# A change to a kernel

A Trainium2 kernel in raw Bass. Each change is traced through the code before it is run; then its result is given, and at the end why.

## The inputs

From the reference program:

~~~python
D_MODEL = 1024
BATCH = 1
SEQ = 256
DEPTH = 2
N_A_LAYERS = DEPTH // 2
N_B_LAYERS = DEPTH - N_A_LAYERS
A_HEADS = 4
A_QK_DIM = D_MODEL // 2 // A_HEADS
A_V_DIM = D_MODEL // A_HEADS
A_CHUNK = 64
GATE_SOFTCAP = 15.0
A_IN_DIM = 2 * A_HEADS * A_QK_DIM + 2 * A_HEADS * A_V_DIM + 2 * A_HEADS
B_GROUPS = ((128, 1), (512, 4), (2048, 16))
N_GROUPS = len(B_GROUPS)
B_HEAD_DIM = 64
B_HEADS = D_MODEL // B_HEAD_DIM
B_BLOCK = 128
REL_BUCKETS = 32
REL_MAX_DIST = 2048
D_FF = 2816
CONV_WIDTH = 3
EPS = 1e-6
kernel_name = "yoco_mlstm_dilated_attn_convffn"
_drawn_inputs = setup_inputs
def setup_inputs(seed: int = 0) -> dict:
    key = jax.random.key(seed)
    ks = jax.random.split(key, 20)
    f32 = jnp.float32
    nrm = lambda k, s, sc: jax.random.normal(k, s, f32) * sc
    att_w = N_GROUPS * B_HEADS * B_HEAD_DIM
    return {
        "x": nrm(ks[0], (BATCH, SEQ, D_MODEL), 1.0),
        "a_norm_g": 1.0 + nrm(ks[1], (N_A_LAYERS, D_MODEL), 0.02),
        "a_w_in": nrm(ks[2], (N_A_LAYERS, D_MODEL, A_IN_DIM), D_MODEL ** -0.5),
        "a_b_if": jnp.concatenate([nrm(ks[3], (N_A_LAYERS, A_HEADS), 0.1),
                                   3.0 + 3.0 * jax.random.uniform(ks[4], (N_A_LAYERS, A_HEADS), f32)], axis=-1),
        "a_hnorm_g": 1.0 + nrm(ks[5], (N_A_LAYERS, A_HEADS, A_V_DIM), 0.02),
        "a_w_out": nrm(ks[6], (N_A_LAYERS, A_HEADS * A_V_DIM, D_MODEL), (A_HEADS * A_V_DIM) ** -0.5),
        "kv_norm_g": 1.0 + nrm(ks[7], (D_MODEL,), 0.02),
        "w_kv": nrm(ks[8], (D_MODEL, 2 * att_w), D_MODEL ** -0.5),
        "b_norm_g": 1.0 + nrm(ks[9], (N_B_LAYERS, D_MODEL), 0.02),
        "b_w_q": nrm(ks[10], (N_B_LAYERS, D_MODEL, att_w), D_MODEL ** -0.5),
        "b_w_out": nrm(ks[11], (N_B_LAYERS, B_HEADS * B_HEAD_DIM, D_MODEL), (B_HEADS * B_HEAD_DIM) ** -0.5),
        "rel_bias": nrm(ks[12], (REL_BUCKETS, N_GROUPS * B_HEADS), 0.5),
        "f_norm_g": 1.0 + nrm(ks[13], (DEPTH, D_MODEL), 0.02),
        "f_w_up": nrm(ks[14], (DEPTH, D_MODEL, 2 * D_FF), D_MODEL ** -0.5),
        "f_conv_w": nrm(ks[15], (DEPTH, CONV_WIDTH, 2 * D_FF), CONV_WIDTH ** -0.5),
        "f_conv_b": nrm(ks[16], (DEPTH, 2 * D_FF), 0.01),
        "f_w_down": nrm(ks[17], (DEPTH, D_FF, D_MODEL), D_FF ** -0.5),
        "final_norm_g": 1.0 + nrm(ks[18], (D_MODEL,), 0.02),
    }
def setup_inputs(seed=0):
    import zlib
    import numpy as np
    out = dict(_drawn_inputs(seed))
    spreads = {}
    factors = {'a_hnorm_g': 4.619,
     'kv_norm_g': 8.0,
     'b_norm_g': 8.0,
     'f_norm_g': 2.861,
     'f_conv_b': 5.929,
     'final_norm_g': 2.901}
    for name, (base, spread) in spreads.items():
        noise = np.random.default_rng([zlib.crc32(name.encode()), seed]).standard_normal(out[name].shape)
        drawn = base * np.exp(spread * noise) if base else spread * noise
        out[name] = __import__('jax').numpy.asarray(drawn.astype(out[name].dtype))
    for name, factor in factors.items():
        out[name] = (out[name] * factor).astype(out[name].dtype)
    return out
~~~

## The kernel

This version passes the check below. Parts that the changes do not touch are left out, as marked.

~~~python
from contextlib import ExitStack
import concourse.bass as bass
import numpy as np
from concourse import mybir
P = 128
D = 1024
S = 256
KD = D // P
NT = S // P
CW = 256
SLOT = KD * CW
RING = 3
AH, DK, DV = 4, 128, 256
FF = 2816
KF = FF // P
PAIRS = FF // CW
NG, BH, DH = 3, 16, 64
HB = CW // DH
NHB = BH // HB
EPS = 1e-6
CAP = 15.0
BUCKETS, MAXD = 32, 2048
GROUPS = ((128, 1), (512, 4), (2048, 16))
DIST = 384
MASKED = -1e30
DOWN_K = ((0, 8), (8, 16), (16, 22))
U_IN, U_AOUT = 0, 12
U_UP0, U_DOWN0 = 16, 38
U_QKV, U_BOUT = 50, 86
U_UP1, U_DOWN1 = 90, 112
U_END = 124
T_IN, T_AOUT = U_IN, U_AOUT
T_UP0, T_DOWN0 = 16, 38
T_QKV, T_BOUT = 42, 78
T_UP1, T_DOWN1 = 82, 104
E_UP0, E_QKV, E_UP1, E_END = 24, 68, 140, 184
WARM = 18
PIECE = 2
SHARE = 7
OB0, OB1 = ((4, 5), (0, 1), (2, 3), (4, 5)), ((0, 1), (2, 3), (4, 5), (0, 1))
HEAD_K = 6
Y_POOL = 5
FB = (2, 3, 0, 1)
V_A, V_KV, V_B, V_F0, V_F1, V_FIN, V_HN = range(0, 56, 8)
V_CONV = 56
V_END = V_CONV + 2 * 4 * 2 * KF
BODY = (("q", 1), ("k", 1), ("q", 2), ("k", 2), ("v", 0), ("v", 1), ("v", 2), ("q", 0), ("k", 0))
U_BODY = 52
F32 = mybir.dt.float32
F32R = mybir.dt.float32r
ALU = mybir.AluOpType
ACT = mybir.ActivationFunctionType
def distance_tables():
    dist = 255 - np.arange(DIST)
    exact = BUCKETS // 2
    d = np.maximum(dist, 0)
    ratio = np.log(np.maximum(d, 1) / exact) / np.log(MAXD / exact)
    large = np.minimum(exact + (ratio * (BUCKETS - exact)).astype(np.int64), BUCKETS - 1)
    bucket = np.where(d < exact, d, large)
    onehot = (bucket[None, :] == np.arange(BUCKETS)[:, None]).astype(np.float32)
    mask = np.stack([np.where((dist >= 0) & (dist % dil == 0) & (dist <= win), 0.0, MASKED)
                     for win, dil in GROUPS]).astype(np.float32)
    group = np.repeat(np.eye(NG, dtype=np.float32), BH, axis=1)
    return onehot, mask, group
def build(nc, xT, vectors, b_if, a_w_in, a_w_out, w_kv, b_w_q, b_w_out, rel_bias, f_w_up,
          f_w_down, onehot, mask, group, out):
    ctx = ExitStack()
    with ctx:
        sems = {}
        def sem(name):
            sems[name] = ctx.enter_context(nc.semaphore(name))
            return sems[name]
        at = [(int(nc.sbuf_base) + 63) // 64 * 64]
        def place(name, shape, dt=F32, arena=None):
            cur = at if arena is None else arena
            n = 4
            for s in shape[1:]:
                n *= s
            t = nc.alloc_sbuf_tensor_at(name, shape, dt, offset=cur[0])
            cur[0] += (n + 63) // 64 * 64
            return t
# ... lines 82 to 84 left out
        X = place("X", [P, KD, S])
# ... lines 86 to 92 left out
        rstd = place("rstd", [P, S + NT])
# ... lines 94 to 98 left out
        ar = [base]
# ... lines 100 to 128 left out
        EE = place("EE", [P, AH, 384], F32, ar)
        SD = place("SD", [P, AH, 384], F32, ar)
        EB = place("EB", [P, AH, S], F32, ar)
        den = place("den", [P, AH, S], F32, ar)
        assert ar[0] <= nc.sbuf_usable_end, ar[0]
        hroot = place("hroot", [P, AH, S], F32, [qk_at])
        hrs = place("hrs", [P, AH, S], F32, [qk_at + AH * S * 4])
        ar = [base]
        hs = place("hs", [P, KF, 2, S], F32R, ar)
        cb = place("cb", [P, 4, S], F32, ar)
        ar = [base]
        QT = place("QT", [P, NG, 2, S], F32, ar)
        KT = place("KT", [P, NG, 2, S], F32, ar)
        Vh = place("Vh", [P, NT, NG, CW], F32R, ar)
        Vl = place("Vl", [P, NT, NG, CW], F32R, ar)
        PTh = place("PTh", [P, HB, NG, 3, P], F32R, ar)
        PTl = place("PTl", [P, HB, NG, 3, P], F32R, ar)
        Bi = place("Bi", [P, 2, NG, S], F32, ar)
        SB = place("SB", [P, 2, NG * S], F32, ar)
        aTs = place("aTs", [P, KD, 2, S], F32R, ar)
        nmx = place("nmx", [P, 2 * HB], F32, ar)
        mxx = place("mxx", [P, 2 * HB], F32, ar)
        lsum = place("lsum", [P, 2 * HB], F32, ar)
        linv = place("linv", [P, 2 * HB], F32, ar)
        carry = place("carry", [P, 2], F32, ar)
        assert ar[0] <= nc.sbuf_usable_end, ar[0]
        ar = [base]
        Y = place("Y", [P, KD, S], F32, ar)
        assert at[0] <= nc.sbuf_usable_end
        bank = [ctx.enter_context(nc.psum_tensor(f"bank{b}", [P, 512], F32)) for b in range(3)]
        two = [ctx.enter_context(nc.psum_tensor(f"banks{b}", [P, 1024], F32)) for b in (34, 56)]
        bank += [two[0][:, 0:512], two[0][:, 512:1024], two[1][:, 0:512], two[1][:, 512:1024]]
        bank.append(ctx.enter_context(nc.psum_tensor("bank7", [P, 512], F32)))
        gb = bank[7][:, :].rearrange("p (c t) -> p c t", c=2)
        hb_ = bank[6][:, :].rearrange("p (c t) -> p c t", c=2)
        def sq(q):
            return sqf[:, :] if q == 8 * 5 - 1 else bank[6 + q % 2][:, 0:S]
        bvd = nc.dram_tensor("bias_by_distance", (NG * BH, DIST), F32, kind="Internal")
# ... lines 167 to 197 left out
                                                   sem("dmax_done"), sem("dinv_done"))
        num_done, hm_done, hsq_done = sem("num_done"), sem("hm_done"), sem("hsq_done")
        hss_done, hroot_done, hrs_done = sem("hss_done"), sem("hroot_done"), sem("hrs_done")
        sig_done, hn_done, hg_done = sem("sig_done"), sem("hn_done"), sem("hg_done")
        mhi_done, mlo_done = sem("mhi_done"), sem("mlo_done")
        t1_done, cA_done, cB_done = sem("t1_done"), sem("cA_done"), sem("cB_done")
        silu_done, mul_done = sem("silu_done"), sem("mul_done")
        hhi_done, hlo_done = sem("hhi_done"), sem("hlo_done")
        sc_done, smax_done, nmx_done = sem("sc_done"), sem("smax_done"), sem("nmx_done")
        exp_done, linv_done, p_done = sem("exp_done"), sem("linv_done"), sem("p_done")
        tr_done, pthi_done, ptlo_done = sem("tr_done"), sem("pthi_done"), sem("ptlo_done")
        vhi_done, pv_done = sem("vhi_done"), sem("pv_done")
        ahi_done, alo_done = sem("ahi_done"), sem("alo_done")
        yg_done = sem("yg_done")
        yn_done, yp_done = sem("yn_done"), sem("yp_done")
        block = ctx.enter_context(nc.Block())
        def rnd(n, i=0, step=0):
            return n // RING + i * (step // RING) if step else n // RING
        def ge(eng, s, v):
            if not (isinstance(v, int) and v <= 0):
                eng.wait_ge(s, v)
        def col(c):
            return vcols[:, c:c + 1]
        def head_out(hb, h, part):
            rows = slice((h % 2) * DH, (h % 2 + 1) * DH)
            dst = aTs[rows, bass.ds(hb * 2 + h // 2, 1), part, :]\
                .rearrange("p a (b t) -> p (a b) t", b=NT)
            src = bank[(7, 4)[h // 2]][rows, (h % 2) * S:(h % 2 + 1) * S]\
                .rearrange("p (b t) -> p b t", b=NT)[:, :, ::-1]
            return dst, src
        def n_v(n):
            last, j = divmod(n - U_BODY, 27)
            return last * 18 + 2 * (j - 4)
        def in_bank(t):
            return 5 if t == 3 else t % 3
        def qkv_bank(u, c, prologue):
            return 5 if prologue and 2 * u + c == 3 else (2 * u + c) % 3
        def conv_col(layer, tap, ch):
            return vcols[:, bass.ds(ch + (V_CONV + (4 * layer + tap) * 2 * KF), 1)]
        @block.sync
        def _(sp):
            def load(n, i, step, src, nk):
                s = n % RING
                if n >= RING:
                    sp.wait_ge(lo_done[s], rnd(n, i, step))
                sp.dma_start(raw[s][:, 0:nk * CW].rearrange("p (k c) -> p k c", c=CW),
                             src).then_inc(raw_in[s], 16)
            def cols(w, c):
                return w.rearrange("(k p) n -> p k n", p=P)[:, :, bass.ds(c, CW)]
# ... lines 247 to 266 left out
                def pair(n, i, step, p):
                    load(n, i, step, cols(w, p * CW), KD)
                    load(n + 1, i, step, cols(w, p * CW + FF), KD)
# ... lines 270 to 279 left out
            def block_unit(n, i, step, hb, kind, g):
                w = b_w_q[0] if kind == "q" else w_kv
                load(n, i, step, cols(w, hb * CW + (g + NG * (kind == "v")) * D), KD)
# ... lines 283 to 319 left out
            def lo(n, i=0, step=0, k0=0):
                s = n % RING
                pool.wait_ge(hi_done[s], rnd(n, i, step) + 1)
                for ka in range(k0 - k0 % PIECE, KD, PIECE):
                    kb, ka = ka + PIECE, max(ka, k0)
                    o = g.tensor_tensor(wlo[s][:, ka:kb, :], raw[s][:, ka * CW:kb * CW]
                                        .rearrange("p (k c) -> p k c", c=CW),
                                        whi[s][:, ka:kb, :].bitcast(F32), ALU.subtract)
                o.then_inc(lo_done[s], 1)
# ... lines 329 to 347 left out
        def _(act):
            a = nc.scalar
            def hi(n, i=0, step=0, k0=0, k1=KD):
                s = n % RING
                act.wait_ge(raw_in[s], (rnd(n, i, step) + 1) * 16)
                if n >= RING:
                    act.wait_ge(w_used[s], rnd(n, i, step))
                o = a.activation(whi[s][:, k0:k1, :], raw[s][:, k0 * CW:k1 * CW]
                                 .rearrange("p (k c) -> p k c", c=CW), ACT.Copy)
                if k1 == KD:
                    o.then_inc(hi_done[s], 1)
            def gained(k, sets):
                for dst, gain in sets:
                    a.activation(dst[:, bass.ds(k, 1), 0, :], X[:, bass.ds(k, 1), :], ACT.Copy,
                                 scale=vcols[:, bass.ds(k + gain, 1)]).then_inc(xhi_done, 1)
            def squared(k, q):
                a.activation(sq(q), X[:, bass.ds(k, 1), :].rearrange("p a t -> p (a t)"),
                             ACT.Square).then_inc(sq_done, 1)
            def post(k, q, sets, i=0, dq=0):
                act.wait_ge(x_new, q + i * dq + (1 - KD))
                act.wait_ge(acc_done, q + i * dq - 1)
                gained(k, sets)
                squared(k, q)
            def warm_root():
                a.activation(wroot[:, :], epsc[:, :], ACT.Sqrt).then_inc(warm, 1)
            def root_of(s, width, b):
                act.wait_ge(ss_done, s + 1)
                if s:
                    act.wait_ge(rstd_done, s)
                a.activation(rstd[:, 0:width], bank[b][:, 0:width], ACT.Sqrt, bias=epsc[:, 0:1],
                             scale=1.0 / D).then_inc(root_done, 1)
            def gate(k):
                act.wait_ge(ev_done, 16 + k + 1)
                a.activation(sig[:, k, :], sig[:, k, :], ACT.Sigmoid).then_inc(sig_done, 1)
            def m_hi(k):
                act.wait_ge(hg_done, k + 1)
                a.activation(xsB[:, k, 0, :], hm[:, k // 2, k % 2, :], ACT.Copy)\
                    .then_inc(mhi_done, 1)
# ... lines 386 to 420 left out
            for u in range(12):
# ... lines 422 to 426 left out
                if u == 3:
                    act.wait_ge(gseq, 2)
                    a.activation(gt[:, :, :], gz[:, :, :], ACT.Tanh, scale=1.0 / CAP).then_inc(gact, 1)
                    act.wait_ge(gact, 1)
                    a.activation(gp[:, :], gt[:, 1, :], ACT.Exp, scale=-CAP).then_inc(gact, 1)
                    act.wait_ge(gact, 2)
                    a.activation(gl[:, :], gp[:, :], ACT.Ln, bias=onec[0:AH, 0:1])\
# ... lines 434 to 438 left out
                if u == 5:
                    for b in range(2):
                        act.wait_ge(eb_done, b + 1)
                        a.activation(EB[:, 2 * b:2 * b + 2, :],
                                     bank[(3, 7)[b]][:, :].rearrange("p (h t) -> p h t", h=2),
                                     ACT.Copy).then_inc(eb_copied, 1)
                    for e in range(2 * AH):
                        h, st = divmod(e, 2)
# ... lines 447 to 478 left out
            def projected(u0, q0, sets):
                hi(u0 + 3)
                for u in range(4):
                    if u == 3:
                        for c in range(2):
                            act.wait_ge(x_new, q0 + 6 + c + (1 - KD))
                            gained(6 + c, sets)
                        for c in range(2):
                            act.wait_ge(acc_done, q0 + 6 + c - 1)
                            squared(6 + c, q0 + 6 + c)
                        warm_root()
                    else:
                        for c in range(2):
                            post(2 * u + c, q0 + 2 * u + c, sets)
                    for n in ((4,), (5,), (), (6,))[u]:
                        hi(u0 + n)
# ... lines 495 to 497 left out
                def first_tap(p, j):
                    g, c = divmod(j, 2)
                    act.wait_ge(ev_done, 4 * p + (e_up + j + 1))
                    ge(act, mul_done if g else silu_done, p + p0)
                    ch = p * 2 + (KF * g + c)
                    a.activation(cb[:, j, :], bank[FB[j]][:, 0:S], ACT.Identity,
                                 scale=conv_col(layer, 2, ch), bias=conv_col(layer, 3, ch))\
                        .then_inc(t1_done, 1)
                def h_hi(p):
                    act.wait_ge(mul_done, p + (p0 + 1))
                    a.activation(hs[:, bass.ds(p * 2, 2), 0, :], hb_, ACT.Copy)\
                        .then_inc(hhi_done, 1)
# ... lines 510 to 544 left out
            def block(i, step, last):
                n0 = U_BODY + (27 if last else 0)
                hb = NHB - 1 if last else i
                def load_bias(h):
                    src = bass.AP(bvd, (hb * HB + h) * DIST, [[1, P], [BH * DIST, NG], [1, S]])
                    act.dma_start(Bi[:, h % 2, :, :], src).then_inc(bi_in[h], 16)
                def soft(s):
                    h, tt = divmod(s, 2)
                    w = NG * P * (1 + tt)
                    act.wait_ge(nmx_done, hb * 8 + (s + 1))
                    a.activation(SB[:, s % 2, 0:w], SB[:, s % 2, 0:w], ACT.Exp,
                                 bias=nmx[:, s:s + 1], accum_out=lsum[:, s:s + 1])\
                        .then_inc(exp_done, 1)
                def v_hi(j, c):
                    if c:
                        act.wait_ge(w_used[(n0 + j) % RING], rnd(n0 + j, i, step) + 1)
                    else:
                        act.wait_ge(tile_done, hb * 9 + (T_QKV + 2 + j + 1))
                    a.activation(Vh[:, c, BODY[j][1], :], bank[(2 * (2 + j) + c) % 3][:, 0:S],
                                 ACT.Copy, scale=rstd[:, S + c:S + c + 1]).then_inc(vhi_done, 1)
                def p_hi(s):
                    h, tt = divmod(s, 2)
                    act.wait_ge(tr_done, hb * 8 + (s + 1))
                    a.activation(PTh[:, h, :, tt:2 * tt + 1, :],
                                 two[1][:, 0:NG * (1 + tt) * P]
                                 .rearrange("p (g b q) -> p g b q", g=NG, b=1 + tt), ACT.Copy)\
                        .then_inc(pthi_done, 1)
                def a_hi(h):
                    act.wait_ge(pv_done, hb * 2 + (h // 2 + 1))
                    a.activation(*head_out(hb, h, 0), ACT.Copy).then_inc(ahi_done, 1)
                act.wait_ge(bv_out, 16)
                load_bias(0)
                load_bias(1)
                for j in range(4):
                    hi(n0 + j + 3, i, step)
                soft(0)
                for m in range(7):
                    if m < 6:
                        v_hi(4 + m // 2, m % 2)
                    soft(m + 1)
                    if m in (0, 2):
                        load_bias(m // 2 + 2)
                    p_hi(m)
                    if m:
                        h0 = (m + 1) % 2 * (KD // 2)
                        hi(n0 + 4 + (m - 1) // 2 + 3, i, step, h0, h0 + KD // 2)
                if not last:
                    hi(n0 + 7 + 3, i, step)
                p_hi(7)
                a_hi(0)
                a_hi(1)
                a_hi(2)
                a_hi(3)
                if not last:
                    hi(n0 + 8 + 3, i, step)
            hi(U_QKV + 3)
            root_of(2, S + NT, 7)
            hi(U_QKV + 4)
            act.wait_ge(rstd_done, 3)
            with act.Fori(0, NHB - 1) as i:
                block(i, 9, False)
            block(0, 0, True)
            projected(U_BOUT, 24, ((xsB, V_F1),))
            ffn(1, U_UP1, E_UP1, U_DOWN1, 32, (), 3)
            for k in range(Y_POOL, KD):
# ... lines 610 to 613 left out
        def _(dve):
            v = nc.vector
            def lo(n, i=0, step=0, k0=0, k1=KD):
                if n % RING or n >= U_END:
                    return
                dve.wait_ge(hi_done[0], rnd(n, i, step) + 1)
                o = v.tensor_tensor(wlo[0][:, k0:k1, :],
                                    raw[0][:, k0 * CW:k1 * CW].rearrange("p (k c) -> p k c", c=CW),
                                    whi[0][:, k0:k1, :].bitcast(F32), ALU.subtract)
                if k1 == KD:
                    o.then_inc(lo_done[0], 1)
            def acc_clear(q):
                if q:
                    dve.wait_ge(ss_done, q // 8)
                v.memset(acc[:, :], 0.0).then_inc(acc_zero, 1)
                dve.wait_ge(acc_zero, q // 8 + 1)
            def gained(k, x0, sets, i=0, dq=0):
                for m, (dst, gain) in enumerate(sets):
                    dve.wait_ge(xhi_done, x0 + m + 1 + i * (dq * len(sets)))
                    v.scalar_tensor_tensor(dst[:, bass.ds(k, 1), 1, :], X[:, bass.ds(k, 1), :],
                                           vcols[:, bass.ds(k + gain, 1)],
                                           dst[:, bass.ds(k, 1), 0, :].bitcast(F32),
                                           ALU.mult, ALU.subtract).then_inc(xlo_done, 1)
            def added(q, i=0, dq=0):
                dve.wait_ge(sq_done, q + i * dq + 1)
                ge(dve, acc_done, q + i * dq)
                v.tensor_tensor(acc[:, :], acc[:, :], sq(q), ALU.add)\
                    .then_inc(acc_done, 1)
            def post(k, q, x0, sets, i=0, dq=0):
                gained(k, x0, sets, i, dq)
                if q < 8 * 5 - 1:
                    added(q, i, dq)
            def gated(k):
                dve.wait_ge(sig_done, k + 1)
                dve.wait_ge(hn_done, k // 2 + 1)
                hk = hm[:, k // 2, k % 2, :]
                v.scalar_tensor_tensor(hk, hk, col(V_HN + k), sig[:, k, :], ALU.mult, ALU.mult)\
                    .then_inc(hg_done, 1)
            def m_lo(k):
                dve.wait_ge(mhi_done, k + 1)
                v.tensor_tensor(xsB[:, k, 1, :], hm[:, k // 2, k % 2, :],
                                xsB[:, k, 0, :].bitcast(F32), ALU.subtract).then_inc(mlo_done, 1)
            def rstd_of(s, width):
                dve.wait_ge(root_done, s + 1)
                v.reciprocal(rstd[:, 0:width], rstd[:, 0:width]).then_inc(rstd_done, 1)
                dve.wait_ge(rstd_done, s + 1)
            def complete(c, m, n, i=0, step=0):
                if c:
                    dve.wait_ge(w_used[n % RING], rnd(n, i, step) + 1)
                else:
                    dve.wait_ge(tile_done, m + 1)
            def residual(k, c, m, n, b, i=0, step=0):
                complete(c, m, n, i, step)
                xk = X[:, bass.ds(k, 1), :].rearrange("p a t -> p (a t)")
                v.tensor_tensor(xk, xk, bank[b][:, 0:S], ALU.add).then_inc(x_new, 1)
            acc_clear(0)
            dve.wait_ge(v_in, 16)
# ... lines 671 to 693 left out
            v.tensor_tensor(wg4[:, :, 2:4, 0:AH], wg[:, :, :].rearrange("p k (j h) -> p k j h", j=2),
                            wg4[:, :, 0:2, 0:AH].bitcast(F32), ALU.subtract).then_inc(wgl_done, 1)
            def head_done(h):
                dve.wait_ge(den_abs, h + 1)
                v.tensor_tensor(den[:, h, :], den[:, h, :], EB[:, h, :], ALU.max)\
                    .then_inc(dmax_done, 1)
                dve.wait_ge(dmax_done, h + 1)
                v.reciprocal(den[:, h, :], den[:, h, :]).then_inc(dinv_done, 1)
                dve.wait_ge(dinv_done, h + 1)
                dve.wait_ge(num_done, h + 1)
                v.tensor_tensor(hm[:, h, :, :],
                                bank[3 + h][:, :].rearrange("p (c t) -> p c t", c=2),
                                den[:, h:h + 1, :].to_broadcast([P, 2, S]), ALU.mult)\
                    .then_inc(hm_done, 1)
            def head_normed(h):
                dve.wait_ge(hroot_done, h // 2 + 1)
                v.reciprocal(hrs[:, h, :], hroot[:, h, :]).then_inc(hrs_done, 1)
                dve.wait_ge(hrs_done, h + 1)
                v.tensor_tensor(hm[:, h, :, :], hm[:, h, :, :],
                                hrs[:, h:h + 1, :].to_broadcast([P, 2, S]), ALU.mult)\
                    .then_inc(hn_done, 1)
# ... lines 715 to 802 left out
            def outproj(u0, t0, q0, x0, sets, banks):
                acc_clear(q0)
                for u in range(4):
                    for c in range(2):
                        residual(2 * u + c, c, t0 + u, u0 + u, banks[u][c])
                    if u == 1:
                        lo(u0 + 3)
                        lo(u0 + 4)
                    for c in range(2):
                        dve.wait_ge(x_new, q0 + 2 * u + c + 1 - KD)
                        post(2 * u + c, q0 + 2 * u + c, x0 + 2 * u + c, sets)
            outproj(U_AOUT, T_AOUT, 8, 8, ((xsA, V_F0),), OB0)
            def ffn(layer, u_up, t_up, u_down, t_down, q0, x0, sets, s):
                f0, p0 = 4 * PAIRS * layer, PAIRS * layer
                def scaled(p, j, n, i, step):
                    g, c = divmod(j, 2)
                    complete(c, p * 2 + (t_up + g), n + g, i, step)
                    u = bank[FB[j]][:, 0:S]
                    v.tensor_tensor(u, u, rstd[:, 0:S], ALU.mult).then_inc(ev_done, 1)
                def taps(p, j):
                    g, c = divmod(j, 2)
                    dve.wait_ge(t1_done, 4 * p + (f0 + j + 1))
                    v.scalar_tensor_tensor(cb[:, j, 1:S], bank[FB[j]][:, 0:S - 1],
                                           conv_col(layer, 1, p * 2 + (KF * g + c)),
                                           cb[:, j, 1:S], ALU.mult, ALU.add).then_inc(cA_done, 1)
                    dve.wait_ge(cA_done, 4 * p + (f0 + j + 1))
                    v.scalar_tensor_tensor(cb[:, j, 2:S], bank[FB[j]][:, 0:S - 2],
                                           conv_col(layer, 0, p * 2 + (KF * g + c)),
                                           cb[:, j, 2:S], ALU.mult, ALU.add).then_inc(cB_done, 1)
                def product(p):
                    dve.wait_ge(silu_done, p + (p0 + 1))
                    dve.wait_ge(cB_done, 4 * p + (f0 + 4))
                    v.tensor_tensor(hb_, gb, cb[:, 2:4, :], ALU.mult).then_inc(mul_done, 1)
                def h_lo(p):
                    dve.wait_ge(hhi_done, p + (p0 + 1))
                    v.tensor_tensor(hs[:, bass.ds(2 * p, 2), 1, :], hb_,
                                    hs[:, bass.ds(2 * p, 2), 0, :].bitcast(F32), ALU.subtract)\
                        .then_inc(hlo_done, 1)
# ... lines 841 to 885 left out
            def block(i, step, last):
                n0 = U_BODY + (27 if last else 0)
                hb = NHB - 1 if last else i
                def evac(j, c):
                    if j < 7 or not last:
                        read_qkv(n0 + j, i, step, hb * 9 + (2 + j), 2 + j, c, *BODY[j])
# ... lines 892 to 909 left out
                def normed(s):
                    w = NG * P * (1 + s % 2)
                    dve.wait_ge(exp_done, hb * 8 + (s + 1))
                    v.reciprocal(linv[:, s:s + 1], lsum[:, s:s + 1]).then_inc(linv_done, 1)
                    dve.wait_ge(linv_done, hb * 8 + (s + 1))
                    v.tensor_scalar(SB[:, s % 2, 0:w], SB[:, s % 2, 0:w], linv[:, s:s + 1], None,
                                    ALU.mult).then_inc(p_done, 1)
                def p_lo(s):
                    h, tt = divmod(s, 2)
                    dve.wait_ge(pthi_done, hb * 8 + (s + 1))
                    v.tensor_tensor(PTl[:, h, :, tt:2 * tt + 1, :],
                                    two[1][:, 0:NG * (1 + tt) * P]
                                    .rearrange("p (g b q) -> p g b q", g=NG, b=1 + tt),
                                    PTh[:, h, :, tt:2 * tt + 1, :].bitcast(F32), ALU.subtract)\
                        .then_inc(ptlo_done, 1)
                def a_lo(h):
                    dve.wait_ge(ahi_done, hb * HB + (h + 1))
                    dst, src = head_out(hb, h, 1)
                    v.tensor_tensor(dst, src, head_out(hb, h, 0)[0].bitcast(F32), ALU.subtract)\
                        .then_inc(alo_done, 1)
                for j in range(4):
                    lo(n0 + j + 2, i, step)
                    evac(j, 0)
                    evac(j, 1)
                biased(0)
                for m in range(7):
                    normed(m)
                    biased(m + 1)
                    if m:
                        h0 = (m + 1) % 2 * (KD // 2)
                        lo(n0 + 4 + (m - 1) // 2 + 2, i, step, h0, h0 + KD // 2)
                    evac(4 + m // 2, m % 2)
                    p_lo(m)
                normed(7)
                evac(7, 1)
                p_lo(7)
                a_lo(0)
                a_lo(1)
                evac(8, 0)
                a_lo(2)
                a_lo(3)
                evac(8, 1)
            def read_qkv(n, i, step, m, u, c, kind, g):
                complete(c, m + T_QKV, n, i, step)
                ps = bank[qkv_bank(u, c, n < U_BODY)][:, 0:S]
                if kind == "q":
                    o = v.scalar_tensor_tensor(
                        QT[:, g, c, :].rearrange("p (a t) -> p a t", a=NT)[:, :, ::-1],
                        ps.rearrange("p (a t) -> p a t", a=NT), DH ** -0.5,
                        rstd[:, 0:S].rearrange("p (a t) -> p a t", a=NT), ALU.mult, ALU.mult)
                elif kind == "k":
                    o = v.tensor_tensor(KT[:, g, c, :], ps, rstd[:, 0:S], ALU.mult)
                else:
                    dve.wait_ge(vhi_done, (n_v(n) + c + 1) + (i * 6 if step else 0))
                    o = v.scalar_tensor_tensor(Vl[:, c, g, :], ps, rstd[:, S + c:S + c + 1],
                                               Vh[:, c, g, :].bitcast(F32), ALU.mult, ALU.subtract)
                o.then_inc(ev_done, 1)
            lo(U_QKV + 2)
            rstd_of(2, S + NT)
            for u in range(2):
                if u:
                    lo(U_QKV + u + 2)
                for c in range(2):
                    read_qkv(U_QKV + u, 0, 0, u, u, c, "qk"[u], 0)
            with dve.Fori(0, NHB - 1) as i:
                block(i, 9, False)
            block(0, 0, True)
            outproj(U_BOUT, T_BOUT, 24, 32, ((xsB, V_F1),), OB1)
            ffn(1, U_UP1, T_UP1, U_DOWN1, T_DOWN1, 32, 40, (), 3)
            rstd_of(4, S)
            for k in range(Y_POOL):
                v.scalar_tensor_tensor(Y[:, k, :], X[:, k, :], col(V_FIN + k), rstd[:, 0:S],
                                       ALU.mult, ALU.mult).then_inc(yn_done, 1)
        @block.tensor
        def _(pe):
            t_ = nc.tensor
            def three(ps, hi_w, lo_w, hi_x, lo_x, first, last):
                t_.matmul(ps, hi_w, hi_x, start=first, stop=False)
                t_.matmul(ps, hi_w, lo_x, start=False, stop=False)
                return t_.matmul(ps, lo_w, hi_x, start=False, stop=last)
            def unit(n, xs, banks, i=0, step=0, ks=(0, KD), ktot=KD, wait_bank=(), k_wait=None,
# ... lines 991 to 999 left out
                for k, c in order:
                    if k_wait and c == 0:
                        k_wait(k)
                    if k == k0 and c < len(wait_bank) and wait_bank[c] is not None:
                        ge(pe, *wait_bank[c])
                    cs = slice(c * P, (c + 1) * P)
# ... lines 1006 to 1016 left out
                    if (k, c) == order[-1] and k == k1 - 1:
                        mm.then_inc(w_used[s], 1)
                    elif last:
                        mm.then_inc(tile_done, 1)
            def sums(s, b, tokens):
                pe.wait_ge(acc_done, 8 * (s + 1))
                mm = t_.matmul(bank[b][:, 0:S], ones[:], acc[:, :], start=True, stop=True)
                if tokens:
                    for tt in range(NT):
                        mm = t_.matmul(bank[b][:, S + tt:S + tt + 1], acc[:, tt * P:(tt + 1) * P],
                                       ones[:, 0:1], start=True, stop=True)
                mm.then_inc(ss_done, 1)
            def first_wait(k):
                pe.wait_ge(xlo_done, k + 1)
                if k == 0:
                    pe.wait_ge(first_lo, 1)
                elif k == 4:
                    pe.wait_ge(lo_done[0], 1)
# ... lines 1035 to 1037 left out
            for u in range(12):
# ... lines 1039 to 1046 left out
                unit(U_IN + u, xsA, [in_bank(t), in_bank(t + 1)],
                     wait_bank=() if u == 1 else waits, part=(2, KD) if u == 1 else None,
                     k_wait=None if u else first_wait,
                     token_major=4 <= u < 8)
                if u == 1:
                    pe.wait_ge(wgl_done, 1)
                    for k in range(KD):
                        for part in range(2):
                            mm = t_.matmul(bank[3][:, 0:S],
                                           wg4[:, k, :, :].rearrange("p j c -> p (j c)"),
                                           xsA[:, k, part, :], start=k == part == 0,
                                           stop=k == KD - 1 and part == 1)
                    mm.then_inc(gates_ps, 1)
                if u == 2:
                    pe.wait_ge(c_in, 64)
# ... lines 1062 to 1065 left out
                if u == 4:
                    pe.wait_ge(gmx_lo, 2)
                    for st in range(NT):
                        mm = t_.transpose(bank[4][:, st * AH:(st + 1) * AH],
                                          gc[:, st * P:(st + 1) * P], ident[0:AH, 0:AH])
                    mm.then_inc(ct_done, 1)
                    for h in range(AH):
                        t_.matmul(bank[5 + h // 2][:, (h % 2) * S:(h % 2 + 1) * S], selr[:, h, :],
                                  gmx[:, 0, :], start=True, stop=True).then_inc(mb_done, 1)
                    for h in range(AH):
                        mm = t_.matmul(bank[(3, 7)[h // 2]][:, (h % 2) * S:(h % 2 + 1) * S],
                                       selr[:, h, :], gmx[:, 1, :], start=True, stop=True)
                        if h % 2:
                            mm.then_inc(eb_done, 1)
                if u == 5:
                    pe.wait_ge(ev_done, 8)
# ... lines 1082 to 1097 left out
                for h in heads:
                    b = bank[3 + h]
                    pe.wait_ge(ev_done, 2 * (4 + h) + 2)
                    for c in range(2):
# ... lines 1102 to 1104 left out
                        mm = t_.matmul(b[:, c * S + P:(c + 1) * S], Vm[:, 1, cs],
                                       SD[:, h, S:384], start=False, stop=True)
                    mm.then_inc(num_done, 1)
                if u in (7, 9):
                    for h in (0, 1) if u == 7 else (2, 3):
# ... lines 1110 to 1113 left out
                        if h % 2:
                            mm.then_inc(hss_done, 1)
            def outproj(u0, e0, xs, k_wait, q0, banks, begun):
                if not begun:
                    unit(u0, xs, banks[0], k_wait=k_wait, part=(0, HEAD_K))
                pe.wait_ge(ev_done, e0)
                unit(u0 + 1, xs, banks[1], part=(0, HEAD_K))
                unit(u0, xs, banks[0], k_wait=k_wait, part=(HEAD_K, KD))
                unit(u0 + 1, xs, banks[1], part=(HEAD_K, KD))
                unit(u0 + 2, xs, banks[2])
                unit(u0 + 3, xs, banks[3], wait_bank=[(x_new, q0 - KD + c + 1) for c in range(2)])
            def ffn(u_up, f0, u_down, p0, xs, x0, q0, s):
                def pair(n, p, i, step, first):
                    for g in range(2):
                        if first:
                            waits = [(x_new, q0 - KD - 3 + 2 * g + c) for c in range(2)]
                        else:
                            waits = [(cB_done, 4 * p + (f0 - 4 + 2 * g + c + 1)) for c in range(2)]
                        unit(n + g, xs, FB[2 * g:2 * g + 2], i, step, wait_bank=waits,
                             k_wait=(lambda k: pe.wait_ge(xlo_done, x0 + k + 1))
                             if first and not g else None)
                        if first and not g:
                            sums(s, 6, False)
# ... lines 1137 to 1148 left out
            ffn(U_UP0, 0, U_DOWN0, 0, xsA, 8, 16, 1)
            def tile_of(n, i, step, ev, u, c, kind, k_wait=None, midway=None):
                s = n % RING
                if c == 0:
# ... lines 1153 to 1158 left out
                for k in range(KD):
                    if k_wait and c == 0:
                        k_wait(k)
                    if midway and k == KD // 2:
# ... lines 1163 to 1168 left out
                    else:
                        mm = three(ps, whi[s][:, k, cs], wlo[s][:, k, cs], xs[:, k, 0, :],
                                   xs[:, k, 1, :], first, last)
                mm.then_inc(w_used[s] if c else tile_done, 1)
            def block(i, step, last):
                n0 = U_BODY + (27 if last else 0)
                hb = NHB - 1 if last else i
                def tile(j, c, midway=None):
                    if j < 7 or not last:
                        tile_of(n0 + j, i, step, hb * 18 + (E_QKV + 2 * (2 + j)), 2 + j, c,
                                BODY[j][0], midway=midway)
                    elif midway:
                        midway()
                def scores(s):
# ... lines 1183 to 1189 left out
                    for g in range(NG):
                        mm = t_.matmul(two[0][:, g * w:(g + 1) * w],
                                       QT[rows, g, h // 2, tt * P:(tt + 1) * P],
                                       KT[rows, g, h // 2, 0:w], start=True, stop=True)
                    mm.then_inc(sc_done, 1)
                def turned(s):
                    tt = s % 2
                    pe.wait_ge(p_done, hb * 8 + (s + 1))
                    if s:
                        pe.wait_ge(ptlo_done, hb * 8 + s)
                    for b in range(NG * (1 + tt)):
                        mm = t_.transpose(two[1][:, b * P:(b + 1) * P],
                                          SB[:, s % 2, b * P:(b + 1) * P], ident[:])
                    mm.then_inc(tr_done, 1)
                def mixed(c, midway=None):
                    pe.wait_ge(ptlo_done, hb * 8 + (4 * c + 4))
                    if c == 0:
                        pe.wait_ge(ev_done, hb * 18 + (E_QKV + 18))
                    else:
                        pe.wait_ge(smax_done, hb * 8 + 8)
                    ps = bank[(7, 4)[c]][:, :].rearrange("p (h t) -> p h t", h=2)
                    cs = slice(c * P, (c + 1) * P)
                    for g in range(NG):
                        if midway and g == 1:
                            midway()
                        for kt in range(NT):
                            ph, pl = (x[:, 2 * c:2 * c + 2, g, 2 * kt:2 + kt, :]
                                      .rearrange("p h b q -> p h (b q)") for x in (PTh, PTl))
                            mm = three(ps[:, :, kt * P:S], Vh[:, kt, g, cs], Vl[:, kt, g, cs],
                                       ph, pl, g == kt == 0, g == NG - 1 and kt == 1)
                    mm.then_inc(pv_done, 1)
                def projected(k0, k1, midway=None):
                    s = U_BOUT % RING
                    pe.wait_ge(lo_done[s], rnd(U_BOUT) + 1)
                    pe.wait_ge(alo_done, HB * (NHB - 1))
                    pe.wait_ge(ev_done, E_UP1)
                    for k in range(k0, k1):
                        if midway and k == k0 + 2:
                            midway()
                        for c in range(2):
                            cs = slice(c * P, (c + 1) * P)
                            three(bank[c][:, 0:S], whi[s][:, k, cs], wlo[s][:, k, cs],
                                  aTs[:, k, 0, :], aTs[:, k, 1, :], k == 0, False)
# ... lines 1233 to 1267 left out
    def cols(a):
        return np.asarray(a).reshape(-1, P).T
# ... lines 1270 to 1283 left out
def kernel(**inputs):
    import concourse.bacc as bacc
    from concourse.bass_utils import run_bass_kernel_spmd
    nc = bacc.Bacc("TRN2", target_bir_lowering=False, num_devices=1)
    arrays = laid_out(inputs)
    args = [nc.dram_tensor(f"in_{n}", a.shape, mybir.dt.from_np(a.dtype), kind="ExternalInput").ap()
            for n, a in arrays.items()]
    out = nc.dram_tensor("out", (P, KD, S), F32, kind="ExternalOutput").ap()
    build(nc, *args, out)
    r = run_bass_kernel_spmd(nc, [{f"in_{n}": a for n, a in arrays.items()}], core_ids=[0])
    return np.ascontiguousarray(r.results[0]["out"].transpose(2, 1, 0).reshape(1, S, D))
~~~

## The check

Each version is built for the chip and then run in the instruction-level simulator with its race detector on. The run must end, and the outputs must be finite and agree with the reference within bounds. A version can fail by a data race, a semaphore race, a deadlock, NaN or inf, wrong values, a read of memory that it has not written, or a refusal by the build. The simulator fills memory that was never written with NaN and refuses most reads of bytes that still belong to an earlier tile.

## Change 1, to the kernel above

~~~diff
--- before.py
+++ after.py
@@ -139,8 +139,7 @@
         ar = [base]
         QT = place("QT", [P, NG, 2, S], F32, ar)
         KT = place("KT", [P, NG, 2, S], F32, ar)
-        Vh = place("Vh", [P, NT, NG, CW], F32R, ar)
-        Vl = place("Vl", [P, NT, NG, CW], F32R, ar)
+        Vs = place("Vs", [P, NT, NG, HB, 2, DH], F32R, ar)
         PTh = place("PTh", [P, HB, NG, 3, P], F32R, ar)
         PTl = place("PTl", [P, HB, NG, 3, P], F32R, ar)
         Bi = place("Bi", [P, 2, NG, S], F32, ar)
@@ -151,6 +150,7 @@
         lsum = place("lsum", [P, 2 * HB], F32, ar)
         linv = place("linv", [P, 2 * HB], F32, ar)
         carry = place("carry", [P, 2], F32, ar)
+        cross = place("cross", [P, S], F32, ar)
         assert ar[0] <= nc.sbuf_usable_end, ar[0]
         ar = [base]
         Y = place("Y", [P, KD, S], F32, ar)
@@ -207,6 +207,7 @@
         exp_done, linv_done, p_done = sem("exp_done"), sem("linv_done"), sem("p_done")
         tr_done, pthi_done, ptlo_done = sem("tr_done"), sem("pthi_done"), sem("ptlo_done")
         vhi_done, pv_done = sem("vhi_done"), sem("pv_done")
+        cross_done, asum_done = sem("cross_done"), sem("asum_done")
         ahi_done, alo_done = sem("ahi_done"), sem("alo_done")
         yg_done = sem("yg_done")
         yn_done, yp_done = sem("yn_done"), sem("yp_done")
@@ -218,12 +219,19 @@
                 eng.wait_ge(s, v)
         def col(c):
             return vcols[:, c:c + 1]
+        def v_part(c, g, part):
+            return Vs[:, c, g, :, part, :]
+        def by_head(ps):
+            return ps.rearrange("p (h e) -> p h e", h=HB)
+        def own_rows(h):
+            return slice((h % 2) * DH, (h % 2 + 1) * DH)
+        def pv_out(h, rows):
+            return bank[(7, 4)[h // 2]][rows, (h % 2) * S:(h % 2 + 1) * S]
         def head_out(hb, h, part):
-            rows = slice((h % 2) * DH, (h % 2 + 1) * DH)
+            rows = own_rows(h)
             dst = aTs[rows, bass.ds(hb * 2 + h // 2, 1), part, :]\
                 .rearrange("p a (b t) -> p (a b) t", b=NT)
-            src = bank[(7, 4)[h // 2]][rows, (h % 2) * S:(h % 2 + 1) * S]\
-                .rearrange("p (b t) -> p b t", b=NT)[:, :, ::-1]
+            src = pv_out(h, rows).rearrange("p (b t) -> p b t", b=NT)[:, :, ::-1]
             return dst, src
         def n_v(n):
             last, j = divmod(n - U_BODY, 27)
@@ -560,8 +568,8 @@
                         act.wait_ge(w_used[(n0 + j) % RING], rnd(n0 + j, i, step) + 1)
                     else:
                         act.wait_ge(tile_done, hb * 9 + (T_QKV + 2 + j + 1))
-                    a.activation(Vh[:, c, BODY[j][1], :], bank[(2 * (2 + j) + c) % 3][:, 0:S],
-                                 ACT.Copy, scale=rstd[:, S + c:S + c + 1]).then_inc(vhi_done, 1)
+                    a.activation(v_part(c, BODY[j][1], 0),
+                                 by_head(bank[(2 * (2 + j) + c) % 3][:, 0:S]), ACT.Copy, scale=rstd[:, S + c:S + c + 1]).then_inc(vhi_done, 1)
                 def p_hi(s):
                     h, tt = divmod(s, 2)
                     act.wait_ge(tr_done, hb * 8 + (s + 1))
@@ -569,8 +577,14 @@
                                  two[1][:, 0:NG * (1 + tt) * P]
                                  .rearrange("p (g b q) -> p g b q", g=NG, b=1 + tt), ACT.Copy)\
                         .then_inc(pthi_done, 1)
+                def a_cross(h):
+                    act.wait_ge(pv_done, hb * 2 + (h // 2 + 1))
+                    if h >= 2:
+                        act.wait_ge(asum_done, hb * HB + (h - 1))
+                    a.activation(cross[own_rows(h), :], pv_out(h, own_rows(h + 1)), ACT.Copy)\
+                        .then_inc(cross_done, 1)
                 def a_hi(h):
-                    act.wait_ge(pv_done, hb * 2 + (h // 2 + 1))
+                    act.wait_ge(asum_done, hb * HB + (h + 1))
                     a.activation(*head_out(hb, h, 0), ACT.Copy).then_inc(ahi_done, 1)
                 act.wait_ge(bv_out, 16)
                 load_bias(0)
@@ -591,10 +605,11 @@
                 if not last:
                     hi(n0 + 7 + 3, i, step)
                 p_hi(7)
-                a_hi(0)
-                a_hi(1)
-                a_hi(2)
-                a_hi(3)
+                for h in (0, 2):
+                    a_cross(h)
+                    a_cross(h + 1)
+                    a_hi(h)
+                    a_hi(h + 1)
                 if not last:
                     hi(n0 + 8 + 3, i, step)
             hi(U_QKV + 3)
@@ -922,6 +937,10 @@
                                     .rearrange("p (g b q) -> p g b q", g=NG, b=1 + tt),
                                     PTh[:, h, :, tt:2 * tt + 1, :].bitcast(F32), ALU.subtract)\
                         .then_inc(ptlo_done, 1)
+                def a_sum(h):
+                    dve.wait_ge(cross_done, hb * HB + (h // 2 * 2 + 2))
+                    ps = pv_out(h, own_rows(h))
+                    v.tensor_tensor(ps, ps, cross[own_rows(h), :], ALU.add).then_inc(asum_done, 1)
                 def a_lo(h):
                     dve.wait_ge(ahi_done, hb * HB + (h + 1))
                     dst, src = head_out(hb, h, 1)
@@ -943,9 +962,13 @@
                 normed(7)
                 evac(7, 1)
                 p_lo(7)
+                a_sum(0)
+                a_sum(1)
                 a_lo(0)
                 a_lo(1)
                 evac(8, 0)
+                a_sum(2)
+                a_sum(3)
                 a_lo(2)
                 a_lo(3)
                 evac(8, 1)
@@ -961,8 +984,10 @@
                     o = v.tensor_tensor(KT[:, g, c, :], ps, rstd[:, 0:S], ALU.mult)
                 else:
                     dve.wait_ge(vhi_done, (n_v(n) + c + 1) + (i * 6 if step else 0))
-                    o = v.scalar_tensor_tensor(Vl[:, c, g, :], ps, rstd[:, S + c:S + c + 1],
-                                               Vh[:, c, g, :].bitcast(F32), ALU.mult, ALU.subtract)
+                    o = v.scalar_tensor_tensor(v_part(c, g, 1), by_head(ps),
+                                               rstd[:, S + c:S + c + 1],
+                                               v_part(c, g, 0).bitcast(F32),
+                                               ALU.mult, ALU.subtract)
                 o.then_inc(ev_done, 1)
             lo(U_QKV + 2)
             rstd_of(2, S + NT)
@@ -1207,16 +1232,18 @@
                         pe.wait_ge(ev_done, hb * 18 + (E_QKV + 18))
                     else:
                         pe.wait_ge(smax_done, hb * 8 + 8)
-                    ps = bank[(7, 4)[c]][:, :].rearrange("p (h t) -> p h t", h=2)
-                    cs = slice(c * P, (c + 1) * P)
-                    for g in range(NG):
-                        if midway and g == 1:
-                            midway()
-                        for kt in range(NT):
-                            ph, pl = (x[:, 2 * c:2 * c + 2, g, 2 * kt:2 + kt, :]
-                                      .rearrange("p h b q -> p h (b q)") for x in (PTh, PTl))
-                            mm = three(ps[:, :, kt * P:S], Vh[:, kt, g, cs], Vl[:, kt, g, cs],
-                                       ph, pl, g == kt == 0, g == NG - 1 and kt == 1)
+                    for h in (2 * c, 2 * c + 1):
+                        for g in range(NG):
+                            if midway and (h, g) == (0, 2):
+                                midway()
+                            for kt in range(NT):
+                                w = Vs[:, kt, g, h, :, :].rearrange("p a e -> p (a e)")
+                                for x in (PTh, PTl):
+                                    mm = t_.matmul(
+                                        pv_out(h, slice(0, P))[:, kt * P:S], w,
+                                        x[:, h, g, 2 * kt:2 + kt, :].rearrange("p b q -> p (b q)"),
+                                        start=g == kt == 0 and x is PTh,
+                                        stop=g == NG - 1 and kt == 1 and x is PTl)
                     mm.then_inc(pv_done, 1)
                 def projected(k0, k1, midway=None):
                     s = U_BOUT % RING
~~~

### Trace

1. Hunks in order.
   - Arena: `Vh`, `Vl` [P,2,3,256] become `Vs` [P,NT,NG,HB,2,DH] in F32R; `cross` [P,256] F32 goes after `carry`.
   - Semaphores: `cross_done` and `asum_done` are added.
   - Helpers: `v_part`, `by_head`, `own_rows`, `pv_out`; `head_out` is rewritten with them.
   - ACT: `v_hi` writes `v_part(..., 0)`; `a_cross` is new; `a_hi` waits on `asum_done`; the tail order changes.
   - DVE: `a_sum` is new and writes banks 7 and 4 in place; `read_qkv` writes `v_part(..., 1)`.
   - PE: `mixed` loops over heads with 128 stationary columns `[hi | lo]`; `midway` moves to `(h, g) == (0, 2)`.

2. Space. `Vh` plus `Vl` took 2 × 2·3·256·4 = 12288 bytes; `Vs` takes 2·3·4·2·64·4 = 12288. So `PTh` and all later tiles keep their offsets, and the only growth is 1024 bytes. This arena's sum is QT, KT, Bi, SB 4 × 6144 = 24576, V 12288, PTh and PTl 36864, aTs 16384, five small tiles 320: 90432, then 91456. The start `base` depends on placements in left-out lines, so the total cannot be formed; `assert ar[0] <= nc.sbuf_usable_end` stays a residual risk.

3. Does `cross` alias something live? It sits at arena bytes 90432 to 91456. The FFN arena ends at 22·2·256·4 + 4096 = 49152, and `Y` at 8192, so neither reaches it. The first stage's arena may, but the first `a_cross` follows `pv_done`, which follows scores, softmax and V of the later stage; that is a long chain through every compute engine.

4. V layout. `by_head(ps)` views 256 columns as (4, 64); `Vs[:, c, g, :, part, :]` is also [P,4,64], with head step 128. Column 64h+e lands at head h, element e. `v_hi` writes part 0 and increments `vhi_done`; `read_qkv` waits for it, reads part 0 and writes part 1, then increments `ev_done`. The counts per unit are unchanged, so `n_v` still holds. Every `Vs` byte is written by units with kind "v", g = 0, 1, 2, c = 0, 1. `mixed(0)` keeps its wait `ev_done >= hb*18 + E_QKV + 18`; with fresh increments on the V writers that wait sees them exactly as it did.

5. The matmul. Weight `Vs[:, kt, g, h, :, :]` is contiguous, 128 columns: hi to output rows 0–63, lo to rows 64–127. Moving `PTh[:, h, g, 0:2, :]` has 256 columns for kt = 0, and `2:3` has 128 for kt = 1, into `pv_out(...)[:, kt*P:S]` of 256 and 128 columns. The shapes agree. Both halves with PTh and PTl give hi·hi, hi·lo, lo·hi and an additional tiny lo·lo. The sum of the two row halves is the wanted head output, slightly more exact.

6. Accumulation bits: does head 1's `start` spoil head 0? The Trainium skill's PSUM page says a first matmul clears the bits, not data, over the whole bank and the quadrants it writes. For c = 0, head 0's 12 matmuls (3 groups, 2 kt, 2 parts) all precede head 1's first, and nothing adds to head 0 afterwards. Head 0's values stay. `start` covers all 256 columns at g = kt = 0 with `PTh`; the following matmuls find set bits. `stop` is on the last one. `pv_done` comes with head 2c+1's last matmul, still once per `mixed`; that page has PSUM writes landing in issue order, so head 2c is finished too.

7. `midway`. The old form fired for g == 1 in either call; the new one fires only in `mixed(0)`. The calls are in left-out lines. If a `midway` were handed to `mixed(1)` it would be lost; the printed lines do not show such a call, so this is carried only as uncertainty. In `mixed(0)` it fires once, after 8 of 24 matmuls, at the same third as before, between matmuls of an open group in bank 7. `turned` writes banks 5 and 6, `scores` 3 and 4, and `tile` 0 to 2, so none of these touches bank 7.

8. Cross copy, rows. h = 0: `cross[0:64]` from bank 7 rows 64–127, columns 0:256. h = 1: `cross[64:128]` from rows 0–63, columns 256:512. h = 2, 3 repeat this in bank 4. `a_sum(0)` adds `cross[0:64]` to rows 0–63 at columns 0:256, hi plus lo; `a_sum(1)` adds hi to lo on rows 64–127. Both match `head_out`, which reads `own_rows(h)`.

9. Operand legality. `a_cross` is an ACT copy, PSUM fp32 to SBUF, with 64 partitions starting at 64 or 0 and output at the other start. The skill's VectorE page, in its held model, treats input and output start quadrants separately; the starts are multiples of 32. `a_sum` has one PSUM input and one SBUF input, both at the same start, with a 4-byte PSUM output: the PSUM page's limit of one PSUM tensor input is kept.

10. Semaphore run, hb = 0. ACT: `a_cross(0)`, `a_cross(1)` after `pv_done >= 1`; `cross_done` = 2. DVE: `a_sum(0)` and `a_sum(1)` wait for 2, giving `asum_done` 1, 2. ACT: `a_hi(0)` waits 1, `a_hi(1)` waits 2. DVE: `a_lo(0)` waits `ahi_done` 1. ACT: `a_cross(2)` waits `pv_done` 2 and `asum_done` 1, `a_cross(3)` waits 2. `a_sum(2)` and `a_sum(3)` wait for `cross_done` 4. At hb = 1 the bases are 4 and 4; the last block, hb = 3, waits up to 16. Each new semaphore has one incrementing engine.

11. Can it lock? `a_hi(0)` now depends on DVE having passed `p_lo(7)` and `evac(7, 1)`. `p_lo(7)` needs `p_hi(7)`, earlier on ACT. `evac(7, 1)` needs unit n0+7, whose `hi` is done in m = 1 and 2, also earlier. `evac(8, 0)` sits between `a_lo(1)` and `a_sum(2)`; unit n0+8's `hi` is at m = 3 and 4. The printed part of the chain has no cycle; `hi(n0 + 11)` stays behind `a_hi(3)` as `a_lo(3)`'s partner did before.

12. Reuse of `cross`. `a_cross(2)` overwrites rows 0–63 after `asum_done >= hb*4 + 1`, that is after `a_sum(0)` read them; `a_cross(3)` waits +2. The next block's `a_cross(0)` follows `a_hi(2)` on ACT, which waited +3, and `a_cross(1)` follows `a_hi(3)` with +4. This closes.

13. Bank conflicts. `a_sum(0)` waits until both copies of bank 7 are done, so ACT's read of rows 0–63 by `a_cross(1)` cannot meet its write. `a_hi(0)` on rows 0–63 may overlap `a_sum(1)` on rows 64–127: same bank, different quadrants, which the PSUM page measured as clean. `a_hi(1)` waits for `a_sum(1)`; `a_lo(0)` beside it uses rows 0–63. `a_cross(2)` reads bank 4 while DVE reads bank 7. DVE's own write-then-read, `a_sum(h)` to `a_lo(h)`, is ordered through `asum_done`, ACT and `ahi_done`.

14. Next block's PE writes. `scores` is partly left out, but the last reader of bank 4 remains `a_lo(3)`, which by its waits follows every new access. `mixed(0)` of the next block waits on `ptlo_done` and `ev_done` values that DVE gives after the former `a_lo`. This too closes.

15. Weighing. No fault was found in the printed lines. The riskiest new access is the in-place `a_sum` write in a bank that ACT also reads, closed by `dve.wait_ge(cross_done, hb * HB + (h // 2 * 2 + 2))` and by `act.wait_ge(asum_done, hb * HB + (h + 1))`. What remains is the unformed space total and the unseen `midway` callers. The forecast is a pass.

Verdict before the run: it passes the check (chance of passing: 82 in 100).

### Result

The version passed the check. It also gave the right result on a Trainium2 chip.

## Why change 1 passed

A near version failed with a data race:

~~~text
PsumBankConflict: PSUM bank conflict (core 0): Activation READ(bank7) and the earlier PE WRITE(bank7) both use PSUM bank 7, partitions 64-95, and nothing orders them: the earlier instruction is PE instruction #3009 and engine Activation is only synchronized with PE instructions through #2997.
Prior Instruction I-6258 :  PE Matmult out=[dt.float32@bank7_set+384:[[512, 128], [1, 128]]] in=[dt.float32r@PTl_111_set+2176:[[4608, 128], [1, 128]], dt.float32r@Vs_109_set+2688:[[3072, 128], [1, 128]]] start_tensor_calc=False stop_tensor_calc=True tile_size=(128, 128) tile_position=(0, 0)  update:S[pv_done]++1
[cut]
~~~

From that version to this one:

~~~diff
--- before.py
+++ after.py
@@ -579,5 +579,5 @@
                         .then_inc(pthi_done, 1)
                 def a_cross(h):
-                    act.wait_ge(pv_done, hb * HB + (h + 1))
+                    act.wait_ge(pv_done, hb * 2 + (h // 2 + 1))
                     if h >= 2:
                         act.wait_ge(asum_done, hb * HB + (h - 1))
@@ -939,5 +939,5 @@
                         .then_inc(ptlo_done, 1)
                 def a_sum(h):
-                    dve.wait_ge(cross_done, hb * HB + (h + 1))
+                    dve.wait_ge(cross_done, hb * HB + (h // 2 * 2 + 2))
                     ps = pv_out(h, own_rows(h))
                     v.tensor_tensor(ps, ps, cross[own_rows(h), :], ALU.add).then_inc(asum_done, 1)
@@ -1245,5 +1245,5 @@
                                         start=g == kt == 0 and x is PTh,
                                         stop=g == NG - 1 and kt == 1 and x is PTl)
-                        mm.then_inc(pv_done, 1)
+                    mm.then_inc(pv_done, 1)
                 def projected(k0, k1, midway=None):
                     s = U_BOUT % RING
~~~

The easiest place to break was `a_cross`. Each `mixed` call puts both heads of a pair in one bank. Before the change each matmul covered both heads and already wrote all 128 rows; now each head has its own matmuls, and with 128 stationary columns `[hi | lo]` they too write all 128 rows. `a_cross(0)` reads rows 64–127 of bank 7 at columns 0–255, and head 1's matmuls write rows 64–127 at columns 256–511. The columns are disjoint, yet it is the same bank and quadrants, which the PSUM page says collide.

What keeps it right is one `mm.then_inc(pv_done, 1)` after both heads, with `act.wait_ge(pv_done, hb * 2 + (h // 2 + 1))`.

The near version raised `pv_done` after each head and let `a_cross` wait for its own head. The message fits: the writer is at `bank7_set+384`, offset 256 + 128, with `Vs` offset 2688 (kt = 1, g = 2, h = 1), so it is head 1's last matmul, #3009. Activation knew only #2997, twelve matmuls earlier: head 0's end. The reader is likely `a_cross(0)`.

The `cross_done` wait `(h // 2 * 2 + 2)` keeps `a_sum(0)`, writing rows 0–63, from `a_cross(1)`, reading those rows; that conflict alone was not run. The deciding rule, bank and quadrant rather than columns, comes from the skill page and the message.

The trace in hindsight. The forecast was right. Steps 6, 10 and 13 decided it: step 6 has `pv_done` "still once per `mixed`", step 10 has `a_cross(0)` waiting for it, and step 13 orders `a_sum` after both copies. The gap is that no step asks whether `a_cross(0)` can meet head 1's writes in bank 7; step 15 named `a_sum` as the riskiest access instead.

Recounted and right: 90432 and 91456 bytes, 12 and 24 matmuls, 8 before `midway`, waits up to 16. Steps 2, 7 and 14 leaned on left-out lines (`base`, the `midway` callers, `scores`). The pass shows that the space suffices and that no needed `midway` is lost. The chip run supports the partition-shifting ACT copy of step 9.

To carry over. When one accumulation is split into two that share a bank and its quadrants, check that every reader waits for the last matmul into that bank and quadrant, not only for the columns it reads, or that the later matmul waits for the reader.
